# A change to a kernel

A Trainium2 kernel in Tile. Each change is traced through the code before it is run; then its result is given, and at the end why.

## The inputs

From the reference program:

~~~python
D_MODEL = 1024
BATCH = 1
SEQ = 1024
DEPTH = 1
N_MIXERS = 2
N_ATTN_LAYERS = (DEPTH + N_MIXERS - 1) // N_MIXERS
N_FOURIER_LAYERS = DEPTH // N_MIXERS
N_DIFF_HEADS = 8
DIFF_HEAD_DIM = D_MODEL // N_DIFF_HEADS // 2
DIFF_V_DIM = 2 * DIFF_HEAD_DIM
Q_BLOCK = 128
N_FOURIER_GROUPS = 4
FOURIER_GROUP_DIM = D_MODEL // N_FOURIER_GROUPS
N_EXPERT_GROUPS = 4
EXPERTS_PER_GROUP = 4
N_EXPERTS = N_EXPERT_GROUPS * EXPERTS_PER_GROUP
EXPERT_TOP_K = 2
D_EXPERT = D_MODEL // 2
N_ADA = 6
ADA_INIT_SCALE = 0.5
EPS = 1e-6
kernel_name = "hybrid_diffattn_fnet_hmoe_adaln"
_drawn_inputs = setup_inputs
def setup_inputs(seed: int = 0) -> dict:
    key = jax.random.key(seed)
    ks = jax.random.split(key, 24)
    D = D_MODEL
    def nrm(k, shape, scale):
        return jax.random.normal(k, shape, jnp.float32) * scale
    return {
        "x": nrm(ks[0], (BATCH, SEQ, D), 1.0),
        "c": nrm(ks[1], (BATCH, D), 1.0),
        "ada_w": nrm(ks[2], (DEPTH, D, N_ADA * D), ADA_INIT_SCALE * D ** -0.5),
        "ada_b": nrm(ks[3], (DEPTH, N_ADA * D), 0.02),
        "norm_mix": 1.0 + nrm(ks[4], (DEPTH, D), 0.02),
        "norm_ffn": 1.0 + nrm(ks[5], (DEPTH, D), 0.02),
        "attn_w_in": nrm(ks[6], (N_ATTN_LAYERS, D, 3 * D), D ** -0.5),
        "attn_lam_q1": nrm(ks[7], (N_ATTN_LAYERS, DIFF_HEAD_DIM), 0.1),
        "attn_lam_k1": nrm(ks[8], (N_ATTN_LAYERS, DIFF_HEAD_DIM), 0.1),
        "attn_lam_q2": nrm(ks[9], (N_ATTN_LAYERS, DIFF_HEAD_DIM), 0.1),
        "attn_lam_k2": nrm(ks[10], (N_ATTN_LAYERS, DIFF_HEAD_DIM), 0.1),
        "attn_subln": 1.0 + nrm(ks[11], (N_ATTN_LAYERS, DIFF_V_DIM), 0.02),
        "attn_w_out": nrm(ks[12], (N_ATTN_LAYERS, N_DIFF_HEADS * DIFF_V_DIM, D), (N_DIFF_HEADS * DIFF_V_DIM) ** -0.5),
        "fourier_w_in": nrm(ks[13], (N_FOURIER_LAYERS, D, D), D ** -0.5),
        "fourier_w_out": nrm(ks[14], (N_FOURIER_LAYERS, D, D), D ** -0.5),
        "router_group_w": nrm(ks[15], (DEPTH, D, N_EXPERT_GROUPS), D ** -0.5),
        "router_group_b": nrm(ks[16], (DEPTH, N_EXPERT_GROUPS), 0.01),
        "router_expert_w": nrm(ks[17], (DEPTH, D, N_EXPERT_GROUPS, EXPERTS_PER_GROUP), D ** -0.5),
        "router_expert_b": nrm(ks[18], (DEPTH, N_EXPERT_GROUPS, EXPERTS_PER_GROUP), 0.01),
        "expert_w_gate": nrm(ks[19], (DEPTH, N_EXPERTS, D, D_EXPERT), D ** -0.5),
        "expert_w_up": nrm(ks[20], (DEPTH, N_EXPERTS, D, D_EXPERT), D ** -0.5),
        "expert_w_down": nrm(ks[21], (DEPTH, N_EXPERTS, D_EXPERT, D), D_EXPERT ** -0.5),
        "norm_final": 1.0 + nrm(ks[22], (D,), 0.02),
    }
def setup_inputs(seed=0):
    import zlib
    import numpy as np
    out = dict(_drawn_inputs(seed))
    spreads = {}
    factors = {'norm_mix': 8.0,
     'norm_ffn': 5.288,
     'attn_lam_q1': 41.56,
     'attn_lam_k1': 60.744,
     'attn_lam_q2': 8.0,
     'attn_lam_k2': 8.0,
     'attn_subln': 7.882,
     'router_group_b': 8.0,
     'router_expert_b': 8.0,
     'norm_final': 8.038}
    for name, (base, spread) in spreads.items():
        noise = np.random.default_rng([zlib.crc32(name.encode()), seed]).standard_normal(out[name].shape)
        drawn = base * np.exp(spread * noise) if base else spread * noise
        out[name] = __import__('jax').numpy.asarray(drawn.astype(out[name].dtype))
    for name, factor in factors.items():
        out[name] = (out[name] * factor).astype(out[name].dtype)
    return out
~~~

## The kernel

This version passes the check below. Parts that the changes do not touch are left out, as marked.

~~~python
import concourse.bass as bass
import concourse.tile as tile
from concourse import mybir
F32 = mybir.dt.float32
F32R = mybir.dt.float32r
BF = mybir.dt.bfloat16
F16 = mybir.dt.float16
I32 = mybir.dt.int32
AF = mybir.ActivationFunctionType
OP = mybir.AluOpType
AX = mybir.AxisListType
PSUM = bass.MemoryType.PSUM
DRAM = bass.MemoryType.DRAM
P = 128
S = 1024
D = 1024
KT = D // P
TB = S // P
H = 8
DH = 64
G = 4
E = 4
NE = G * E
F = 512
EPS = 1e-6
LAM_INIT = 0.2
PAD_ROWS = P
def f(ap):
    return ap.bitcast(F32)
def build(tc, x, c, ada_w, ada_b, norm_mix, norm_ffn, w_in, lq1, lk1, lq2, lk2, subln, w_out,
# ... lines 31 to 37 left out
    def bcast(row):
        return row.to_broadcast([P, row.shape[-1]])
    const = tc.alloc_tile_pool(name="const", bufs=1)
    dram = tc.alloc_tile_pool(name="dram", bufs=1, space=DRAM)
    od = dram.tile([H, P, S], F32, name="od")
    h2d = dram.tile([S + PAD_ROWS, D], F32, name="h2d")
    accd = dram.tile([S + PAD_ROWS, D], F32, name="accd")
    modd = dram.tile([4, D], F32, name="modd")
# ... lines 46 to 48 left out
    ident = const.tile([P, P], F32, name="ident")
    ones = const.tile([P, P], F32, name="ones")
    onesm = const.tile([P, P], F32, name="onesm")
    epst = const.tile([P, 1], F32, name="epst")
    cols = const.tile([P, 40], F32, name="cols")
    scol = const.tile([P, KT], F32, name="scol")
    shcol = const.tile([P, KT], F32, name="shcol")
    gcol = const.tile([P, 1], F32, name="gcol")
    nlam = const.tile([P, 1], F32, name="nlam")
    L = const.tile([P, TB, 20], F32, name="L")
    hpool = tc.alloc_tile_pool(name="hT", bufs=1)
    hH = hpool.tile([P, KT, S], F32R, name="hH", tag="hH")
    hL = hpool.tile([P, KT, S], F32R, name="hL", tag="hL")
    wpool = tc.alloc_tile_pool(name="w", bufs=2)
    WB = 2
    negd_pool = tc.alloc_tile_pool(name="negd", bufs=1)
    negd = negd_pool.tile([P, 1920], F16, name="negd")
    ps = tc.alloc_tile_pool(name="ps", bufs=1, space=PSUM)
    st = tc.alloc_tile_pool(name="start", bufs=1)
    def ps_s():
        return ps.tile([P, S], F32, name="S", bufs=2)
    def ps_mm():
        return ps.tile([P, 512], F32, name="mm", bufs=2)
    def ps_tp():
        return ps.tile([P, 4, P], F32, name="tp")
    def ps_av():
        return ps.tile([P, 512], F32, name="av")
    LD = 16
    def ld_tile():
        return st.tile([P, D], F32, name="ld", bufs=LD)
    crow = st.tile([8, P], F32, name="crow")
# ... lines 80 to 85 left out
    rows = st.tile([32, P], F32, name="rows")
# ... lines 87 to 89 left out
    NQ = 4
    QC = D // NQ
    KQ = KT // NQ
    adv = ada_w[:, 0:2 * D].rearrange("(k p) (j n) -> p k j n", p=P, j=2)
    aw = {}
    def load_aw(qt):
        for kh in range(0, KT, 2):
            a = ld_tile().rearrange("p (k j n) -> p k j n", k=2, j=2)
            for j in range(2):
                nc.sync.dma_start(a[:, :, j], adv[:, kh:kh + 2, j, qt * QC:(qt + 1) * QC])
            for i in range(2):
                aw[qt, kh + i] = a[:, i]
    Q, K, V = {}, {}, {}
    WS = {}
    def load_raw_w(h, m, raw=None):
        if raw is None:
            raw = wpool.tile([P, KT, P], F32, name="wraw", bufs=2)
        n0 = m * D + h * P
        nc.sync.dma_start(raw, w_in[:, :, n0:n0 + P])
        return raw
    def split_w(h, m, raw, pool=None, eng=nc.gpsimd):
        nb = 1 if pool else 2
        wh = (pool or wpool).tile([P, KT, P], F32R, name="wh", bufs=nb)
        wl = (pool or wpool).tile([P, KT, P], F32R, name="wl", bufs=nb)
        nc.scalar.copy(wh, raw)
        eng.tensor_tensor(wl, raw, f(wh), op=OP.subtract)
        WS[h, m] = (wh, wl)
    def load_split(h, m):
        split_w(h, m, load_raw_w(h, m))
# ... lines 119 to 121 left out
    idn = st.tile([P, P], F32, name="idn")
    nc.gpsimd.iota(idn, pattern=[[-1, P]], base=0, channel_multiplier=1, allow_small_or_imprecise_dtypes=True)
# ... lines 124 to 127 left out
    nc.gpsimd.iota(negd, pattern=[[-1, 1920]], base=896, channel_multiplier=1, allow_small_or_imprecise_dtypes=True)
    condc = const.tile([P, KT], F32, name="condc")
    cond = st.tile([P, KT], F32, name="cond")
# ... lines 131 to 134 left out
    xT = st.tile([P, KT, S], F32, name="xT")
    ss = st.tile([P, TB], F32, name="ss")
    rst = st.tile([P, TB], F32, name="rst")
    def square(t):
        nc.scalar.activation(ps_s(), xb[t], AF.Square, accum_out=ss[:, t:t + 1])
    def macc_step(qt, k):
        a = aw[qt, k]
        if k == 0:
            MA[qt] = st.tile([P, 2, QC], F32, name="macc", bufs=1)
            nc.vector.tensor_scalar(MA[qt], a, condc[:, 0:1], None, op0=OP.mult)
        else:
            nc.vector.scalar_tensor_tensor(MA[qt], a, condc[:, k:k + 1], MA[qt], op0=OP.mult, op1=OP.add)
    MA = {}
# ... lines 148 to 162 left out
        nc.scalar.activation(r, r, AF.Exp, scale=-0.5)
# ... lines 164 to 210 left out
    def chain_mm(pq, h, m, ch, k):
        wh, wl = WS[h, m]
        n = slice(ch * 512, (ch + 1) * 512)
        for i, (w, t) in enumerate(((wh, hH), (wh, hL), (wl, hH))):
            nc.tensor.matmul(pq, w[:, k], t[:, k, n], start=(k == 0 and i == 0), stop=(k == KT - 1 and i == 2))
            yield
    def quarter_chains(qt, ms, at=None):
        for k in range(qt * KQ, (qt + 1) * KQ):
            if at and k == qt * KQ + 1:
                at()
            for i in range(3):
                for m, ch in ms:
                    wh, wl = WS[0, m]
                    w, t = ((wh, hH), (wl, hH), (wh, hL))[i]
                    nc.tensor.matmul(chains[m, ch], w[:, k], t[:, k, ch * 512:(ch + 1) * 512],
                                     start=(k == 0 and i == 0), stop=(k == KT - 1 and i == 2))
# ... lines 227 to 229 left out
    for k in range(KT):
        macc_step(0, k)
    split_w(0, 2, wr[2], st, nc.vector)
    mod_quarter(0)
    for qt in range(NQ):
        if qt + 1 < NQ:
            quarter_chains(qt, order, lambda: mod_quarter(qt + 1))
        else:
            quarter_chains(qt, order[:3])
            quarter_chains(qt, order[3:])
    nc.vector.tensor_scalar(gcol, cols[:, 32:33], 1.0 - LAM_INIT, None, op0=OP.mult)
    lamv = st.tile([P, 4, DH], F32, name="lamv")
    for i, a in enumerate((lq1, lk1, lq2, lk2)):
        nc.sync.dma_start(lamv[:, i], bcast(a))
    lsum = st.tile([P, 2], F32, name="lsum")
    for i in range(2):
        lj = st.tile([P, DH], F32, name="lj")
        nc.vector.tensor_tensor(lj, lamv[:, 2 * i], lamv[:, 2 * i + 1], op=OP.mult)
        nc.vector.tensor_reduce(lsum[:, i:i + 1], lj, axis=AX.X, op=OP.add)
    nc.scalar.activation(lsum, lsum, AF.Exp)
    nc.vector.tensor_tensor(nlam, lsum[:, 1:2], lsum[:, 0:1], op=OP.subtract)
    nc.vector.tensor_scalar(nlam, nlam, LAM_INIT, None, op0=OP.subtract)
    zr = st.tile([P, 256], F32, name="zr")
    nc.gpsimd.memset(zr, 0.0)
    for i in range(4):
        nc.sync.dma_start(h2d[S:S + PAD_ROWS, i * 256:(i + 1) * 256], zr)
        nc.sync.dma_start(accd[S:S + PAD_ROWS, i * 256:(i + 1) * 256], zr)
    st.release()
    at = tc.alloc_tile_pool(name="attn", bufs=1, reuse_waits="tile")
    def evac_q(h, ch, pq):
        sc = DH ** -0.5 * 2.0 ** (h + 1)
        a = at.tile([P, 2, 512], F32R, name="Q", bufs=3)
        nc.scalar.activation(a[0:64, 0], pq[0:64], AF.Copy, scale=sc)
        nc.scalar.activation(a[64:128, 1], pq[64:128], AF.Copy, scale=sc)
        nc.vector.scalar_tensor_tensor(a[64:128, 0], pq[0:64], sc, f(a[0:64, 0]), op0=OP.mult, op1=OP.subtract)
        nc.vector.scalar_tensor_tensor(a[0:64, 1], pq[64:128], sc, f(a[64:128, 1]), op0=OP.mult, op1=OP.subtract)
        Q[h, ch] = a
    def evac_k(h, ch, pk):
        if ch == 0:
            K[h, 0] = at.tile([P, 3, S], F32R, name="K", bufs=2)
        b = K[h, ch] = K[h, 0]
        n = slice(ch * 512, (ch + 1) * 512)
        nc.scalar.copy(b[:, 0, n], pk)
        if h == 0:
            nc.scalar.copy(b[64:128, 1, n], pk[0:64])
            nc.scalar.copy(b[0:64, 2, n], pk[64:128])
        nc.vector.tensor_tensor(b[0:64, 1, n], pk[0:64], f(b[0:64, 0, n]), op=OP.subtract)
        nc.vector.tensor_tensor(b[64:128, 2, n], pk[64:128], f(b[64:128, 0, n]), op=OP.subtract)
        if h:
            nc.gpsimd.tensor_copy(b[64:128, 1, n], f(b[0:64, 0, n]))
            nc.gpsimd.tensor_copy(b[0:64, 2, n], f(b[64:128, 0, n]))
    def evac_v(h, ch, pv):
        vt = at.tile([P, 512], F32, name="vt")
        nc.scalar.copy(vt, pv)
        return vt
    def finish_v(h, ch, vt):
        pt = ps_mm()
        for i in range(4):
            nc.tensor.transpose(pt[:, i * P:(i + 1) * P], vt[:, i * P:(i + 1) * P], ident)
            yield
        v = at.tile([P, 2, 512], F32R, name="V", bufs=4)
        nc.scalar.copy(v[:, 0], pt)
        nc.vector.tensor_tensor(v[:, 1], pt, f(v[:, 0]), op=OP.subtract)
        V[h, ch] = v
    def mm_gen(h, m, ch):
        pq = ps_mm()
        for k in range(KT):
            yield from chain_mm(pq, h, m, ch, k)
        return pq
# ... lines 299 to 324 left out
    def fill(n):
        while n > 0 and fill_q and fill_q[0][0] <= now[0]:
            try:
                next(fill_q[0][1])
                n -= 1
            except StopIteration:
                fill_q.pop(0)
    def until(d, key):
        while key not in d:
            fill(1)
    def qk(h, qb):
# ... lines 336 to 342 left out
        es, rs = [], []
# ... lines 344 to 353 left out
        for m in range(2):
            e = at.tile([P, S], F32, name="E", bufs=4)
            mn = at.tile([P, 1], F32, name="mn", bufs=4)
# ... lines 357 to 359 left out
            sm = at.tile([P, 1], F32, name="sm", bufs=4)
            nc.scalar.activation(e, e, AF.Exp, bias=mn, scale=-1.0, accum_out=sm)
            r = at.tile([P, 1], F32, name="r", bufs=4)
# ... lines 363 to 365 left out
        r2 = at.tile([P, 1], F32, name="r2", bufs=4)
        nc.scalar.activation(es[0], es[0], AF.Copy, scale=rs[0])
        nc.vector.tensor_tensor(r2, rs[1], nlam, op=OP.mult)
        nc.vector.scalar_tensor_tensor(es[0], es[1], r2, es[0], op0=OP.mult, op1=OP.add)
        return es[0]
    AT = {}
    def tr(h, qb, a, kk):
        if qb % 2 == 0 and kk == 0:
            AT[h, qb // 2] = (at.tile([P, KT, 256], F32R, name="aH", bufs=2),
                              at.tile([P, KT, 256], F32R, name="aL", bufs=2))
# ... lines 376 to 381 left out
        with tc.high_priority(offset=60):
            nc.scalar.copy(th[:, kk * 4:kk * 4 + 4, q], pt)
            nc.vector.tensor_tensor(tl[:, kk * 4:kk * 4 + 4, q], pt, f(th[:, kk * 4:kk * 4 + 4, q]), op=OP.subtract)
    def av(h, qp):
# ... lines 386 to 396 left out
        sq = at.tile([P, 256], F32, name="sq", bufs=2)
        nc.scalar.activation(sq, o, AF.Square)
        return h, qp, po, sq
    def av_norm(h, qp, po, sq):
        o = po[:, 0:256]
        ms = po[:, 256:512]
        nc.tensor.matmul(ms, onesm, sq, start=True, stop=True)
        nc.scalar.activation(sq, ms, AF.Ln, bias=epst)
        nc.scalar.activation(sq, sq, AF.Exp, scale=-0.5)
        on = at.tile([P, 256], F32, name="on", bufs=2)
        nc.vector.scalar_tensor_tensor(on, o, gcol, sq, op0=OP.mult, op1=OP.mult)
        nc.sync.dma_start(od[h, :, qp * 256:(qp + 1) * 256], on)
    def mod_gen():
        for j in range(8):
            c0 = 2 * D + j * 512
            acc = at.tile([P, 512], F32, name="macc2")
            aws = []
            for k in range(KT):
                a = at.tile([P, 512], F32, name="aw2", bufs=2)
# ... lines 416 to 421 left out
            bb = at.tile([1, 512], F32, name="bb", tag="aw2", bufs=2)
# ... lines 423 to 427 left out
    A = {}
    q1 = ps_av()
    for k in range(KT):
        for _ in chain_mm(q1, 0, 0, 1, k):
# ... lines 432 to 439 left out
    for ch in range(2):
        for _ in finish_v(0, ch, v0[ch]):
            pass
    evac_q(0, 1, q1)
    start_order.__exit__(None, None, None)
    tc.no_sync_barrier()
    def post_consts():
        cst = at.tile([P, 3, D], F32, name="K", bufs=2)
        g1b, sh2b, s2b = (cst[:, i] for i in range(3))
        nfb = at.tile([P, D], F32, name="V", bufs=4)
        nc.sync.dma_start(g1b, bcast(modd[0:1]))
        nc.sync.dma_start(sh2b, bcast(modd[1:2]))
        nc.sync.dma_start(s2b, bcast(modd[2:3]))
        nc.sync.dma_start(nfb, bcast(norm_ffn))
        nc.vector.scalar_tensor_tensor(s2b, s2b, 1.0, nfb, op0=OP.add, op1=OP.mult)
        return g1b, sh2b, s2b
    def router_bias():
        srow = at.tile([8, P], F32, name="srow", tag="on", bufs=2)
        nc.sync.dma_start(srow, modd[1:2].rearrange("b (k p) -> (b k) p", p=P))
        pt = ps_tp().rearrange("p a b -> p (a b)")
        nc.tensor.transpose(pt[:, 0:8], srow, ident[0:8, 0:8])
        shc = at.tile([P, KT], F32, name="shc", tag="sq", bufs=2)
        nc.vector.tensor_copy(shc, pt[:, 0:8])
        sw = at.tile([P, KT, 20], F32, name="sw", tag="on", bufs=2)
        nc.vector.tensor_tensor(sw, wr20, shc[:, :, None].to_broadcast([P, KT, 20]), op=OP.mult)
        pb = ps_tp().rearrange("p a b -> p (a b)")[:, 0:20]
        for k in range(KT):
            nc.tensor.matmul(pb, ones, sw[:, k], start=(k == 0), stop=(k == KT - 1))
        nc.vector.tensor_tensor(br20, br20, pb, op=OP.add)
    WO = []
    def load_wo(h):
        if not WO:
            WO.append(hpool.tile([P, H, D], F32R, name="woH", tag="hH"))
            WO.append(hpool.tile([P, H, D], F32R, name="woL", tag="hL"))
        wr = wpool.tile([P, D], F32, name="wraw", bufs=2)
        nc.sync.dma_start(wr, w_out[:, h])
        nc.scalar.copy(WO[0][:, h], wr)
        nc.gpsimd.tensor_tensor(WO[1][:, h], wr, f(WO[0][:, h]), op=OP.subtract)
    def post_gen(cst):
        g1b, sh2b, s2b = cst
        st = {}
        def load(t):
            tk = slice(t * P, (t + 1) * P)
            orw = wpool.tile([P, H, P], F32, name="wraw", bufs=2)
            nc.sync.dma_start(orw, od.rearrange("h p t -> p h t")[:, :, tk])
            oH = wpool.tile([P, H, P], F32R, name="wh", bufs=2)
            oL = wpool.tile([P, H, P], F32R, name="wl", bufs=2)
            nc.scalar.copy(oH, orw)
            nc.vector.tensor_tensor(oL, orw, f(oH), op=OP.subtract)
            st[t] = [oH, oL]
        def chunk(t, n):
            oH, oL = st[t][:2]
            ns = slice(n * 512, (n + 1) * 512)
            py = ps_mm()
            for h in range(H):
                for s, (w, wt) in enumerate(((oH, WO[0]), (oH, WO[1]), (oL, WO[0]))):
                    nc.tensor.matmul(py, w[:, h], wt[:, h, ns], start=(h == 0 and s == 0), stop=(h == H - 1 and s == 2))
                    yield
            a, xt, sq, rst = st[t][2:6]
            nc.vector.tensor_tensor(a[:, ns], py, g1b[:, ns], op=OP.mult)
            nc.vector.tensor_tensor(xt[:, ns], xt[:, ns], a[:, ns], op=OP.add)
            nc.vector.tensor_tensor(a[:, ns], xt[:, ns], s2b[:, ns], op=OP.mult)
            nc.scalar.activation(py, xt[:, ns], AF.Square, accum_out=sq[:, n:n + 1])
            if n == 0:
                nc.scalar.activation(sq[:, 0:1], sq[:, 0:1], AF.Identity, scale=1.0 / D, bias=epst)
            else:
                nc.scalar.activation(rst, sq[:, 1:2], AF.Ln, scale=1.0 / D, bias=sq[:, 0:1])
                nc.scalar.activation(rst, rst, AF.Exp, scale=-0.5)
                nc.sync.dma_start(accd[t * P:(t + 1) * P], xt)
        def trans(t, kk, pt=None):
            a = st[t][2]
            if kk == 0:
                st[t].append(at.tile([P, KT, P], F32, name="Q", bufs=3))
            h2T = st[t][6]
            if pt is None:
                pt = ps_tp() if kk == 0 else ps_av().rearrange("p (a b) -> p a b", b=P)
            for i in range(4):
                k = kk * 4 + i
                nc.tensor.transpose(pt[:, i], a[:, k * P:(k + 1) * P], ident)
                yield
            nc.scalar.copy(h2T[:, kk * 4:kk * 4 + 4], pt)
        def write_h2(t):
            a, rst = st[t][2], st[t][5]
            nc.vector.scalar_tensor_tensor(a, a, rst, sh2b, op0=OP.mult, op1=OP.add)
            nc.sync.dma_start(h2d[t * P:(t + 1) * P], a)
        def router(t, ks, pl):
            h2T = st[t][6]
            for k in ks:
                nc.tensor.matmul(pl, h2T[:, k], wr20[:, k], start=(k == 0), stop=(k == KT - 1))
                yield
            if k == KT - 1:
                nc.vector.scalar_tensor_tensor(L[:, t], pl, st[t][5], br20, op0=OP.mult, op1=OP.add)
        def pl_tp():
            return ps_tp().rearrange("p a b -> p (a b)")[:, 0:20]
        load(0)
        for t in range(TB):
            if t + 1 < TB:
                while now[0] < 7 * 8 + 2 * ((t + 1) // 2) + 4 and now[0] < 64:
                    yield
                load(t + 1)
            tg, nb = ("V", 4) if t % 2 else ("Q", 3)
            xt = at.tile([P, D], F32, name="xt", tag="V", bufs=4)
            nc.sync.dma_start(xt, x[t * P:(t + 1) * P])
            st[t] += [at.tile([P, D], F32, name="hrow", tag=tg, bufs=nb), xt,
                      const.tile([P, 2], F32, name="s2", bufs=2), const.tile([P, 1], F32, name="r2", bufs=2)]
            yield from chunk(t, 0)
            if t == 0:
                router_bias()
            if t:
                yield from trans(t - 1, 0)
                yield from trans(t - 1, 1)
            if t < TB - 1:
                yield from chunk(t, 1)
                if t:
                    yield from router(t - 1, range(KT), pl_tp())
                    write_h2(t - 1)
        t = TB - 1
        last_order = tc.manual_schedule(engines={mybir.EngineType.Activation, mybir.EngineType.DVE})
        last_order.__enter__()
        write_h2(t - 1)
        c1 = chunk(t, 1)
        for _ in range(12):
            next(c1)
        yield from trans(t, 0, ps_s()[:, 0:512].rearrange("p (a b) -> p a b", b=P))
        yield from router(t - 1, range(KT), pl_tp())
        for _ in range(11):
            next(c1)
        pl = ps_s()[:, 0:20]
        yield from router(t, range(4), pl)
        for _ in c1:
            pass
        yield from trans(t, 1)
        yield from router(t, range(4, KT), pl)
        write_h2(t)
        last_order.__exit__(None, None, None)
    wr20 = const.tile([P, KT, 20], F32, name="wr20")
    nc.sync.dma_start(wr20[:, :, 0:4], rgw[0].rearrange("(k p) g -> p k g", p=P))
    nc.sync.dma_start(wr20[:, :, 4:20], rew[0].rearrange("(k p) g e -> p k (g e)", p=P))
    br20 = const.tile([P, 20], F32, name="br20")
    nc.sync.dma_start(br20[:, 0:4], bcast(rgb))
    nc.sync.dma_start(br20[:, 4:20], bcast(reb.rearrange("b g e -> b (g e)")))
    seq = [(h, qb) for h in range(H) for qb in range(8)]
    for h in range(1, H):
        fill_q.append(((h - 1) * 8 + (h > 1), gens.get(h) or qkv_gen(h)))
    mods = mod_gen()
    pend = None
    norm_pend = None
    for i, (h, qb) in enumerate(seq):
# ... lines 588 to 590 left out
        if h == H - 1 and qb in (2, 3):
            for j in range(4):
                load_wo((qb - 2) * 4 + j)
            if qb == 3:
                cst = post_consts()
                fill_q.append((7 * 8 + 4, post_gen(cst)))
        if i + 1 < len(seq):
            A[seq[i + 1]] = qk(*seq[i + 1])
# ... lines 599 to 610 left out
        if i >= 2:
            for _ in range(2 if i % 4 == 0 else 1):
                next(mods, None)
        if qb % 2 == 1:
            pend = (h, qb // 2)
# ... lines 616 to 620 left out
    fill(1 << 30)
    at.release()
    ps.release()
    negd_pool.release()
    wpool.release()
    hpool.release()
    mp = tc.alloc_tile_pool(name="moe", bufs=1, reuse_waits="tile")
    mps = tc.alloc_tile_pool(name="moep", bufs=1, space=PSUM, reuse_waits="tile")
    mw = tc.alloc_tile_pool(name="moew", bufs=1, reuse_waits="tile")
    WP = {}
    NP = 12
    NSLOT = 16
    HP = 100
    NRAW = 8
    SPL = (0, 0, 0, 0, 40, 50, 60, 70, 80, 90, 100, 110)
    RAW = {}
    def load_raw(e, i):
        raw = mw.tile([P, 1024], F32, name="wraw", bufs=NRAW)
        if i < 8:
            src = (wg if i % 2 == 0 else wu)[0, e].rearrange("(k p) n -> p k n", p=P)
            hf, kk = i // 4, (i // 2) % 2
            nc.sync.dma_start(raw.rearrange("p (k n) -> p k n", k=4),
                              src[:, kk * 4:kk * 4 + 4, hf * 256:hf * 256 + 256])
        else:
            nc.sync.dma_start(raw, wd[0, e, (i - 8) * P:(i - 7) * P])
        RAW[e, i] = raw
    def split_piece(e, i):
        raw = RAW.pop((e, i))
        high = mw.tile([P, 1024], F32R, name="whi", bufs=NSLOT)
        low = mw.tile([P, 1024], F32R, name="wlo", bufs=NSLOT)
        nc.scalar.copy(high, raw)
        (nc.gpsimd if i in (2, 3) else nc.vector).tensor_tensor(low, raw, f(high), op=OP.subtract)
        WP[e, i] = (high, low)
    nraw, nsplit = [0], [0]
    def raw_to(n):
        while nraw[0] < min(n, NE * NP):
            load_raw(*divmod(nraw[0], NP))
            nraw[0] += 1
    def split_to(n):
        while nsplit[0] < min(n, NE * NP):
            split_piece(*divmod(nsplit[0], NP))
            nsplit[0] += 1
            raw_to(nsplit[0] + NRAW)
    raw_to(NRAW)
    split_to(NSLOT - NP)
    iop = mp.tile([P, P], F32, name="iop", tag="xa")
    nc.gpsimd.iota(iop, pattern=[[1, P]], base=0, channel_multiplier=-1, allow_small_or_imprecise_dtypes=True)
    scr2 = mp.tile([P, D], F32, name="scr2", tag="xb")
    ut = scr2[:, 256:320].bitcast(BF)
    nc.vector.tensor_scalar(ut, iop, 0.0, None, op0=OP.is_gt)
    ob = scr2[:, 320:384].bitcast(BF)
    nc.vector.memset(ob, 1.0)
    io1 = mp.tile([P, 2 * P], BF, name="io1")
    nc.gpsimd.iota(io1, pattern=[[1, 2 * P]], base=1, channel_multiplier=0, allow_small_or_imprecise_dtypes=True)
    pri = mp.tile([P, 4], F32, name="pri")
    nc.gpsimd.iota(pri, pattern=[[-1, 4]], base=4, channel_multiplier=0, allow_small_or_imprecise_dtypes=True)
    pj = mp.tile([P, 1], F32, name="pj")
    nc.gpsimd.iota(pj, pattern=[[0, 1]], base=S, channel_multiplier=1, allow_small_or_imprecise_dtypes=True)
    njn = mp.tile([P, 1], F32, name="njn")
    nc.gpsimd.iota(njn, pattern=[[0, 1]], base=0, channel_multiplier=-1, allow_small_or_imprecise_dtypes=True)
    g2b = mp.tile([P, D], F32, name="g2b")
    nc.scalar.dma_start(g2b, bcast(modd[3:4]))
    v = nc.vector
    scr = mp.tile([P, D], F32, name="scr", tag="yo")
    used = [0]
    def rtile(n, *shape, dt=F32):
        m = 1
        for d in shape:
            m *= d
        w = m if dt == F32 else m // 2
        a = scr[:, used[0]:used[0] + w]
        used[0] += w
        assert used[0] <= D
        if dt != F32:
            a = a.bitcast(dt)
        if len(shape) == 1:
            return a
        names = ["d%d" % i for i in range(len(shape))]
        return a.rearrange("p (%s) -> p %s" % (" ".join(names), " ".join(names)),
                           **{k: d for k, d in zip(names[1:], shape[1:])})
    prib = pri[:, None, :].to_broadcast([P, TB, 4])
    def onehot_max(name, src, mx):
        v.tensor_reduce(mx, src, axis=AX.X, op=OP.max)
        o = rtile(name, TB, 4)
        wm = rtile(name + "w", TB)
        v.tensor_tensor(o, src, mx[:, :, None].to_broadcast([P, TB, 4]), op=OP.is_equal)
        v.tensor_tensor(o, o, prib, op=OP.mult)
        v.tensor_reduce(wm, o, axis=AX.X, op=OP.max)
        v.tensor_tensor(o, o, wm[:, :, None].to_broadcast([P, TB, 4]), op=OP.is_equal)
        return o
    gl = L[:, :, 0:4]
    el = L[:, :, 4:20].rearrange("p t (g e) -> p t g e", g=G)
    gmax = rtile("gmax", TB)
    oG = onehot_max("oG", gl, gmax)
    ge = rtile("ge", TB, 4)
    v.tensor_tensor(ge, gl, gmax[:, :, None].to_broadcast([P, TB, 4]), op=OP.subtract)
    nc.scalar.activation(ge, ge, AF.Exp)
    gw = rtile("gw", TB)
    v.tensor_reduce(gw, ge, axis=AX.X, op=OP.add)
    v.reciprocal(gw, gw)
    oGb = oG[:, :, :, None].to_broadcast([P, TB, G, E])
    t16 = rtile("t16", TB, G, E)
    v.tensor_tensor(t16, el, oGb, op=OP.mult)
    es = rtile("es", TB, E)
    v.tensor_reduce(es, t16.rearrange("p t g e -> p t e g"), axis=AX.X, op=OP.add)
    m1 = rtile("m1", TB)
    o1 = onehot_max("o1", es, m1)
    lim = rtile("lim", TB, E)
    v.tensor_scalar(lim, o1, 0.5, -3.0e38, op0=OP.subtract, op1=OP.mult)
    v.tensor_tensor(es, es, lim, op=OP.min)
    m2 = rtile("m2", TB)
    o2 = onehot_max("o2", es, m2)
    d2 = rtile("d2", TB)
    v.tensor_tensor(d2, m2, m1, op=OP.subtract)
    nc.scalar.activation(d2, d2, AF.Exp)
    w1 = rtile("w1", TB)
    v.tensor_scalar(w1, d2, 1.0, None, op0=OP.add)
    v.reciprocal(w1, w1)
    v.tensor_tensor(w1, w1, gw, op=OP.mult)
    v.tensor_tensor(d2, d2, w1, op=OP.mult)
    ew = rtile("ew", TB, E)
    t4 = rtile("t4", TB, E)
    v.tensor_tensor(ew, o1, w1[:, :, None].to_broadcast([P, TB, E]), op=OP.mult)
    v.tensor_tensor(t4, o2, d2[:, :, None].to_broadcast([P, TB, E]), op=OP.mult)
    v.tensor_tensor(ew, ew, t4, op=OP.add)
    v.tensor_tensor(t4, o1, o2, op=OP.add)
    gates = rtile("gates", TB, G, E)
    v.tensor_tensor(gates, oGb, ew[:, :, None, :].to_broadcast([P, TB, G, E]), op=OP.mult)
    mk = rtile("mk", TB, G, E)
    v.tensor_tensor(mk, oGb, t4[:, :, None, :].to_broadcast([P, TB, G, E]), op=OP.mult)
    mkb = rtile("mkb", TB, NE, dt=BF)
    v.tensor_copy(mkb, mk.rearrange("p t g e -> p t (g e)"))
    ppos = mps.tile([P, TB, NE], F32, name="idx")
    nc.tensor.matmul(ppos, ut, mkb, start=True, stop=False)
    for t in range(TB - 1):
        nc.tensor.matmul(ppos[:, t + 1:], ob, mkb[:, t:t + 1].to_broadcast([P, TB - 1 - t, NE]),
                         start=False, stop=(t == TB - 2))
    pos1 = mp.tile([P, TB, NE], F32, name="pos1")
    v.scalar_tensor_tensor(pos1, ppos, 1.0, mk.rearrange("p t g e -> p t (g e)"), op0=OP.add, op1=OP.mult)
    pcnt = mps.tile([P, NE], F32, name="idx")
    for t in range(TB):
        nc.tensor.matmul(pcnt, ob, mkb[:, t], start=(t == 0), stop=(t == TB - 1))
    cnt = mp.tile([P, NE], I32, name="cnt")
    v.tensor_copy(cnt, pcnt)
    aux = mp.tile([P, TB, NE, 6], BF, name="aux")
    ti = scr2[:, 0:P].rearrange("p (t e) -> p t e", t=TB)
    nc.gpsimd.iota(ti, pattern=[[0, TB], [0, NE]], base=0, channel_multiplier=1,
                   allow_small_or_imprecise_dtypes=True)
    v.tensor_copy(aux[:, :, :, 0], ti)
    ti2 = scr2[:, P:2 * P].rearrange("p (t e) -> p t e", t=TB)
    nc.gpsimd.iota(ti2, pattern=[[P, TB], [0, NE]], base=-S, channel_multiplier=0,
                   allow_small_or_imprecise_dtypes=True)
    v.tensor_copy(aux[:, :, :, 1], ti2)
    v.memset(aux[:, :, :, 2], 1.0)
    gr = gates.rearrange("p t g e -> p t (g e)")
    for i in range(3):
        v.tensor_copy(aux[:, :, :, 3 + i], gr)
        if i < 2:
            v.tensor_tensor(gr, gr, aux[:, :, :, 3 + i], op=OP.subtract)
    def slots(e, nb, base=None):
        eng = nc.gpsimd if base is None else v
        oh = mp.tile([P, TB, 2 * P], BF, name="oh")
        n = nb * P
        if base is None:
            for t in range(TB):
                eng.tensor_scalar(oh[:, t, :n], io1[:, :n], pos1[:, t, e:e + 1], None, op0=OP.is_equal)
        else:
            for t in range(TB):
                v.tensor_scalar(oh[:, t, :n], io1[:, :n], base, pos1[:, t, e:e + 1], op0=OP.add, op1=OP.is_equal)
        return oh
    def slots_mm(e, nb, oh):
        pi = mps.tile([P, 2, 6], F32, name="idx")
        for b in range(nb):
            for t in range(TB):
                nc.tensor.matmul(pi[:, b], oh[:, t, b * P:(b + 1) * P], aux[:, t, e], start=(t == 0), stop=(t == TB - 1))
        ax = mp.tile([P, 2, 6], F32, name="ax", bufs=2)
        v.tensor_copy(ax[:, :nb], pi[:, :nb])
        tt = mp.tile([P, 2, 4], F32, name="tt", bufs=4)
        idx = mp.tile([P, 2], I32, name="ix", bufs=4)
        v.tensor_scalar(tt[:, :nb, 0], ax[:, :nb, 2], njn, pj, op0=OP.mult, op1=OP.add)
        v.tensor_tensor(tt[:, :nb, 1], ax[:, :nb, 0], ax[:, :nb, 1], op=OP.add)
        v.tensor_tensor(idx[:, :nb], tt[:, :nb, 0], tt[:, :nb, 1], op=OP.add)
        v.tensor_tensor(tt[:, :nb, 2], ax[:, :nb, 3], ax[:, :nb, 4], op=OP.add)
        v.tensor_tensor(tt[:, :nb, 3], tt[:, :nb, 2], ax[:, :nb, 5], op=OP.add)
        return idx, tt
    def gather(idx, b, tag):
        xg = mp.tile([P, D], F32, name="xg" + tag, tag=tag)
        nc.gpsimd.indirect_dma_start(out=xg, out_offset=None, in_=h2d,
                                     in_offset=bass.IndirectOffsetOnAxis(ap=idx[:, b:b + 1], axis=0))
        return xg
    def xpose(xg, XT=None):
        if XT is None:
            XT = mp.tile([P, 2, KT, P], F32R, name="XT", bufs=2)
        for kk in range(2):
            pt = mps.tile([P, 4, P], F32, name="xt", bufs=2)
            for i in range(4):
                k = kk * 4 + i
                nc.tensor.transpose(pt[:, i], xg[:, k * P:(k + 1) * P], ident)
                yield
            r = slice(kk * 4, kk * 4 + 4)
            with tc.high_priority(offset=HP):
                nc.scalar.copy(XT[:, 0, r], pt)
                v.tensor_tensor(XT[:, 1, r], pt, f(XT[:, 0, r]), op=OP.subtract)
        return XT
    def run(g):
        try:
            while True:
                next(g)
        except StopIteration as r:
            return r.value
    def block(e, XT, idx, tt, b, hooks=()):
        hooks = list(hooks)
        count = [0]
        py = [mps.tile([P, 512], F32, name="py%d" % i) for i in range(2)]
        def step():
            while hooks and hooks[0][0] <= count[0]:
                hooks.pop(0)[1]()
            count[0] += 1
        def gu(hf):
            pg = mps.tile([P, 2, 256], F32, name="gu", bufs=2)
            for k in range(KT):
                for xi, wi in ((0, 0), (0, 1), (1, 0)):
                    for i in range(2):
                        step()
                        nc.tensor.matmul(pg[:, i], XT[:, xi, k], WP[e, hf * 4 + (k // 4) * 2 + i][wi].rearrange("p (k n) -> p k n", k=4)[:, k % 4],
                                         start=(k == 0 and xi == 0 and wi == 0 and i == 0),
                                         stop=(k == KT - 1 and xi == 1 and i == 1), skip_group_check=True)
                        yield
            sl = mp.tile([P, 256], F32, name="sl")
            with tc.high_priority(offset=HP):
                nc.scalar.activation(sl, pg[:, 0], AF.Silu)
                v.scalar_tensor_tensor(sl, sl, tt[:, b, 3:4], pg[:, 1], op0=OP.mult, op1=OP.mult)
            return sl
        def hid(sl):
            ph = mps.tile([P, 2, P], F32, name="tp")
            for i in range(2):
                nc.tensor.transpose(ph[:, i], sl[:, i * P:(i + 1) * P], ident)
            hT = mp.tile([P, 2, 2, P], F32R, name="hid", bufs=2)
            with tc.high_priority(offset=HP):
                nc.scalar.copy(hT[:, 0], ph)
                v.tensor_tensor(hT[:, 1], ph, f(hT[:, 0]), op=OP.subtract)
            return hT
        def down(hf, hT):
            for n in range(2):
                ns = slice(n * 512, (n + 1) * 512)
                for i in range(2):
                    for xi, wi in ((0, 0), (0, 1), (1, 0)):
                        step()
                        nc.tensor.matmul(py[n], hT[:, xi, i], WP[e, 8 + hf * 2 + i][wi][:, ns],
                                         start=(hf == 0 and i == 0 and xi == 0 and wi == 0),
                                         stop=(hf == 1 and i == 1 and xi == 1), skip_group_check=True)
        s0 = run(gu(0))
        g1 = gu(1)
        for _ in range(20):
            next(g1)
        h0 = hid(s0)
        s1 = run(g1)
        down(0, h0)
        h1 = hid(s1)
        for count[0] in (200, 201):
            step()
        down(1, h1)
        yo = mp.tile([P, D], F32, name="yo")
        v.tensor_tensor(yo[:, 0:512], py[0], g2b[:, 0:512], op=OP.mult)
        nc.scalar.copy(yo[:, 512:1024], py[1])
        nc.gpsimd.tensor_tensor(yo[:, 512:1024], yo[:, 512:1024], g2b[:, 512:1024], op=OP.mult)
        nc.gpsimd.indirect_dma_start(out=accd, out_offset=bass.IndirectOffsetOnAxis(ap=idx[:, b:b + 1], axis=0),
                                     in_=yo, in_offset=None, compute_op=OP.add)
    ns = {0: slots_mm(0, 2, slots(0, 2))}
    XG = {(0, 0): gather(ns[0][0], 0, "xa"), (0, 1): gather(ns[0][0], 1, "xb")}
    ns[1] = slots_mm(1, 2, slots(1, 2))
    XT = run(xpose(XG[0, 0]))
    XG[1, 0] = gather(ns[1][0], 0, "xa")
    bs = mp.tile([P, 1], F32, name="bs")
    moe_order = tc.manual_schedule(engines={mybir.EngineType.Activation, mybir.EngineType.DVE})
    moe_order.__enter__()
    cnts = [nc.values_load(cnt[0:1, e:e + 1], min_val=0, max_val=S) for e in range(NE)]
    for e in range(NE):
        idx, tt = ns[e]
        n = cnts[e]
        hooks = []
        if e + 1 < NE:
            xp = [None]
            def xpose_half(e=e, xp=xp):
                if xp[0] is None:
                    xp[0] = xpose(XG[e + 1, 0])
                    for _ in range(4):
                        next(xp[0])
                else:
                    xp[0] = run(xp[0])
            hooks += [(90, xpose_half), (200, xpose_half)]
        if e + 2 < NE:
            oh = slots(e + 2, 2)
            def smm(e=e, oh=oh):
                ns[e + 2] = slots_mm(e + 2, 2, oh)
            def gat(e=e):
                XG[e + 2, 0] = gather(ns[e + 2][0], 0, "xa")
            hooks += [(107, smm), (201, gat)]
        s0 = nsplit[0]
        for j in range(NP):
            hooks.append((SPL[j], lambda j=j: split_to(s0 + j + 1)))
        hooks.sort(key=lambda hk: hk[0])
        block(e, XT, idx, tt, 0, hooks)
        tc.no_sync_barrier()
        with tc.If(n > P):
            block(e, run(xpose(XG[e, 1], XT)), idx, tt, 1)
            tc.no_sync_barrier()
            with tc.If(n > 2 * P):
                v.memset(bs, float(2 * P))
                with tc.For_i(2 * P, n, P):
                    ix, tx = slots_mm(e, 1, slots(e, 1, base=bs))
                    xc = gather(ix, 0, "yo")
                    block(e, run(xpose(xc, XT)), ix, tx, 0)
                    v.tensor_scalar(bs, bs, float(P), None, op0=OP.add)
        if e + 1 < NE:
            XG[e + 1, 1] = gather(ns[e + 1][0], 1, "xb")
            XT = xp[0]
    moe_order.__exit__(None, None, None)
    mw.release()
    mps.release()
    mp.release()
    fp = tc.alloc_tile_pool(name="fin", bufs=3)
    nfin = fp.tile([P, D], F32, name="nfin", bufs=1)
    nc.scalar.dma_start(nfin, bcast(norm_final.rearrange("(b n) -> b n", b=1)))
    for t in range(TB):
        xa = fp.tile([P, D], F32, name="xa")
        nc.sync.dma_start(xa, accd[t * P:(t + 1) * P])
        jk = fp.tile([P, D], F32, name="jk")
        s3 = fp.tile([P, 1], F32, name="s3")
        nc.scalar.activation(jk, xa, AF.Square, accum_out=s3)
        nc.scalar.activation(s3, s3, AF.Ln, scale=1.0 / D, bias=epst)
        nc.scalar.activation(s3, s3, AF.Exp, scale=-0.5)
# ... lines 953 to 958 left out
_INS = ["x", "c", "ada_w", "ada_b", "norm_mix", "norm_ffn", "attn_w_in", "attn_lam_q1", "attn_lam_k1",
        "attn_lam_q2", "attn_lam_k2", "attn_subln", "attn_w_out", "router_group_w", "router_group_b",
        "router_expert_w", "router_expert_b", "expert_w_gate", "expert_w_up", "expert_w_down", "norm_final"]
def kernel(**inputs):
# ... lines 963 to 967 left out
    for name in _INS:
        a = np.ascontiguousarray(inputs[name])
        arrays["in_" + name] = a
        args.append(nc.dram_tensor("in_" + name, a.shape, mybir.dt.from_np(a.dtype), kind="ExternalInput").ap())
    o = nc.dram_tensor("out_0", (1, S, D), F32, kind="ExternalOutput").ap()
# ... lines 973 to 977 left out
~~~

## The check

Each version is built for the chip and then run in the instruction-level simulator with its race detector on. The run must end, and the outputs must be finite and agree with the reference within bounds. A version can fail by a data race, a semaphore race, a deadlock, NaN or inf, wrong values, a read of memory that it has not written, or a refusal by the build. The simulator fills memory that was never written with NaN and refuses most reads of bytes that still belong to an earlier tile. Tile gives a tile its slot at its first write; tiles of one tag take their slots in the order in which the code first writes them, while other ready work may be reordered; a deadlock over slots is found when the kernel is built.

## Change 1, to the kernel above

~~~diff
--- before.py
+++ after.py
@@ -256,6 +256,8 @@
         nc.sync.dma_start(accd[S:S + PAD_ROWS, i * 256:(i + 1) * 256], zr)
     st.release()
     at = tc.alloc_tile_pool(name="attn", bufs=1, reuse_waits="tile")
+    for tag, w, nb in (("Q", D, 3), ("K", 3 * S, 2), ("V", D, 4)):
+        at.tile([P, w], F32R, name=tag, bufs=nb)
     def evac_q(h, ch, pq):
         sc = DH ** -0.5 * 2.0 ** (h + 1)
         a = at.tile([P, 2, 512], F32R, name="Q", bufs=3)
@@ -466,6 +468,7 @@
         for k in range(KT):
             nc.tensor.matmul(pb, ones, sw[:, k], start=(k == 0), stop=(k == KT - 1))
         nc.vector.tensor_tensor(br20, br20, pb, op=OP.add)
+    moe_order = tc.manual_schedule(engines={mybir.EngineType.Activation, mybir.EngineType.DVE})
     WO = []
     def load_wo(h):
         if not WO:
@@ -554,24 +557,23 @@
                     yield from router(t - 1, range(KT), pl_tp())
                     write_h2(t - 1)
         t = TB - 1
-        last_order = tc.manual_schedule(engines={mybir.EngineType.Activation, mybir.EngineType.DVE})
-        last_order.__enter__()
+        moe_order.__enter__()
         write_h2(t - 1)
         c1 = chunk(t, 1)
         for _ in range(12):
             next(c1)
         yield from trans(t, 0, ps_s()[:, 0:512].rearrange("p (a b) -> p a b", b=P))
         yield from router(t - 1, range(KT), pl_tp())
-        for _ in range(11):
-            next(c1)
+        for _ in c1:
+            yield
         pl = ps_s()[:, 0:20]
         yield from router(t, range(4), pl)
-        for _ in c1:
-            pass
         yield from trans(t, 1)
         yield from router(t, range(4, KT), pl)
-        write_h2(t)
-        last_order.__exit__(None, None, None)
+        a = st[t][2]
+        nc.scalar.activation(a, a, AF.Copy, scale=st[t][5])
+        nc.gpsimd.tensor_tensor(a, a, sh2b, op=OP.add)
+        nc.sync.dma_start(h2d[t * P:(t + 1) * P], a)
     wr20 = const.tile([P, KT, 20], F32, name="wr20")
     nc.sync.dma_start(wr20[:, :, 0:4], rgw[0].rearrange("(k p) g -> p k g", p=P))
     nc.sync.dma_start(wr20[:, :, 4:20], rew[0].rearrange("(k p) g e -> p k (g e)", p=P))
@@ -634,6 +636,9 @@
     NRAW = 8
     SPL = (0, 0, 0, 0, 40, 50, 60, 70, 80, 90, 100, 110)
     RAW = {}
+    for tag, dt, nb, skip in (("wlo", F32R, NSLOT, 1), ("whi", F32R, NSLOT, 10), ("wraw", F32, NRAW, 1)):
+        for _ in range(skip):
+            mw.tile([P, 1024], dt, name=tag, bufs=nb)
     def load_raw(e, i):
         raw = mw.tile([P, 1024], F32, name="wraw", bufs=NRAW)
         if i < 8:
@@ -645,12 +650,16 @@
             nc.sync.dma_start(raw, wd[0, e, (i - 8) * P:(i - 7) * P])
         RAW[e, i] = raw
     def split_piece(e, i):
-        raw = RAW.pop((e, i))
+        split_hi(e, i)
+        split_lo(e, i)
+    def split_hi(e, i):
         high = mw.tile([P, 1024], F32R, name="whi", bufs=NSLOT)
         low = mw.tile([P, 1024], F32R, name="wlo", bufs=NSLOT)
-        nc.scalar.copy(high, raw)
-        (nc.gpsimd if i in (2, 3) else nc.vector).tensor_tensor(low, raw, f(high), op=OP.subtract)
+        nc.scalar.copy(high, RAW[e, i])
         WP[e, i] = (high, low)
+    def split_lo(e, i):
+        high, low = WP[e, i]
+        (nc.gpsimd if i in (2, 3) else nc.vector).tensor_tensor(low, RAW.pop((e, i)), f(high), op=OP.subtract)
     nraw, nsplit = [0], [0]
     def raw_to(n):
         while nraw[0] < min(n, NE * NP):
@@ -662,7 +671,6 @@
             nsplit[0] += 1
             raw_to(nsplit[0] + NRAW)
     raw_to(NRAW)
-    split_to(NSLOT - NP)
     iop = mp.tile([P, P], F32, name="iop", tag="xa")
     nc.gpsimd.iota(iop, pattern=[[1, P]], base=0, channel_multiplier=-1, allow_small_or_imprecise_dtypes=True)
     scr2 = mp.tile([P, D], F32, name="scr2", tag="xb")
@@ -708,77 +716,92 @@
         v.tensor_reduce(wm, o, axis=AX.X, op=OP.max)
         v.tensor_tensor(o, o, wm[:, :, None].to_broadcast([P, TB, 4]), op=OP.is_equal)
         return o
+    def first_max(name, src, mx):
+        v.tensor_reduce(mx, src, axis=AX.X, op=OP.max)
+        o = rtile(name, TB, 4)
+        wm = rtile(name + "w", TB)
+        v.tensor_tensor(o, src, mx[:, :, None].to_broadcast([P, TB, 4]), op=OP.is_equal)
+        yield o
+        v.tensor_tensor(o, o, prib, op=OP.mult)
+        v.tensor_reduce(wm, o, axis=AX.X, op=OP.max)
+        yield
+        v.tensor_tensor(o, o, wm[:, :, None].to_broadcast([P, TB, 4]), op=OP.is_equal)
+        yield
+    aux = mp.tile([P, TB, NE, 6], BF, name="aux")
+    ti = scr2[:, 0:P].rearrange("p (t e) -> p t e", t=TB)
+    nc.gpsimd.iota(ti, pattern=[[0, TB], [0, NE]], base=0, channel_multiplier=1,
+                   allow_small_or_imprecise_dtypes=True)
+    nc.gpsimd.tensor_copy(aux[:, :, :, 0], ti)
+    ti2 = scr2[:, P:2 * P].rearrange("p (t e) -> p t e", t=TB)
+    nc.gpsimd.iota(ti2, pattern=[[P, TB], [0, NE]], base=-S, channel_multiplier=0,
+                   allow_small_or_imprecise_dtypes=True)
+    nc.gpsimd.tensor_copy(aux[:, :, :, 1], ti2)
+    nc.gpsimd.memset(aux[:, :, :, 2], 1.0)
     gl = L[:, :, 0:4]
     el = L[:, :, 4:20].rearrange("p t (g e) -> p t g e", g=G)
-    gmax = rtile("gmax", TB)
-    oG = onehot_max("oG", gl, gmax)
+    gmax, gw, m1, m2, d2, w1 = (rtile(n, TB) for n in ("gmax", "gw", "m1", "m2", "d2", "w1"))
+    fm = first_max("oG", gl, gmax)
+    oG = next(fm)
     ge = rtile("ge", TB, 4)
     v.tensor_tensor(ge, gl, gmax[:, :, None].to_broadcast([P, TB, 4]), op=OP.subtract)
     nc.scalar.activation(ge, ge, AF.Exp)
-    gw = rtile("gw", TB)
-    v.tensor_reduce(gw, ge, axis=AX.X, op=OP.add)
-    v.reciprocal(gw, gw)
+    next(fm)
+    next(fm)
     oGb = oG[:, :, :, None].to_broadcast([P, TB, G, E])
     t16 = rtile("t16", TB, G, E)
     v.tensor_tensor(t16, el, oGb, op=OP.mult)
+    v.tensor_scalar(ut, iop, 0.0, None, op0=OP.is_gt)
     es = rtile("es", TB, E)
     v.tensor_reduce(es, t16.rearrange("p t g e -> p t e g"), axis=AX.X, op=OP.add)
-    m1 = rtile("m1", TB)
-    o1 = onehot_max("o1", es, m1)
+    v.tensor_reduce(gw, ge, axis=AX.X, op=OP.add)
+    fm = first_max("o1", es, m1)
+    o1 = next(fm)
+    v.reciprocal(gw, gw)
+    next(fm)
+    next(fm)
     lim = rtile("lim", TB, E)
     v.tensor_scalar(lim, o1, 0.5, -3.0e38, op0=OP.subtract, op1=OP.mult)
     v.tensor_tensor(es, es, lim, op=OP.min)
-    m2 = rtile("m2", TB)
-    o2 = onehot_max("o2", es, m2)
-    d2 = rtile("d2", TB)
+    fm = first_max("o2", es, m2)
+    o2 = next(fm)
     v.tensor_tensor(d2, m2, m1, op=OP.subtract)
     nc.scalar.activation(d2, d2, AF.Exp)
-    w1 = rtile("w1", TB)
+    next(fm)
+    v.memset(ob, 1.0)
+    next(fm)
+    t4 = rtile("t4", TB, E)
+    v.tensor_tensor(t4, o1, o2, op=OP.add)
     v.tensor_scalar(w1, d2, 1.0, None, op0=OP.add)
-    v.reciprocal(w1, w1)
-    v.tensor_tensor(w1, w1, gw, op=OP.mult)
-    v.tensor_tensor(d2, d2, w1, op=OP.mult)
-    ew = rtile("ew", TB, E)
-    t4 = rtile("t4", TB, E)
-    v.tensor_tensor(ew, o1, w1[:, :, None].to_broadcast([P, TB, E]), op=OP.mult)
-    v.tensor_tensor(t4, o2, d2[:, :, None].to_broadcast([P, TB, E]), op=OP.mult)
-    v.tensor_tensor(ew, ew, t4, op=OP.add)
-    v.tensor_tensor(t4, o1, o2, op=OP.add)
-    gates = rtile("gates", TB, G, E)
-    v.tensor_tensor(gates, oGb, ew[:, :, None, :].to_broadcast([P, TB, G, E]), op=OP.mult)
-    mk = rtile("mk", TB, G, E)
-    v.tensor_tensor(mk, oGb, t4[:, :, None, :].to_broadcast([P, TB, G, E]), op=OP.mult)
     mkb = rtile("mkb", TB, NE, dt=BF)
-    v.tensor_copy(mkb, mk.rearrange("p t g e -> p t (g e)"))
+    v.tensor_tensor(mkb.rearrange("p t (g e) -> p t g e", g=G), oGb, t4[:, :, None, :].to_broadcast([P, TB, G, E]),
+                    op=OP.mult)
     ppos = mps.tile([P, TB, NE], F32, name="idx")
     nc.tensor.matmul(ppos, ut, mkb, start=True, stop=False)
     for t in range(TB - 1):
         nc.tensor.matmul(ppos[:, t + 1:], ob, mkb[:, t:t + 1].to_broadcast([P, TB - 1 - t, NE]),
                          start=False, stop=(t == TB - 2))
+    v.reciprocal(w1, w1)
+    v.tensor_tensor(w1, w1, gw, op=OP.mult)
+    v.tensor_tensor(d2, d2, w1, op=OP.mult)
     pos1 = mp.tile([P, TB, NE], F32, name="pos1")
-    v.scalar_tensor_tensor(pos1, ppos, 1.0, mk.rearrange("p t g e -> p t (g e)"), op0=OP.add, op1=OP.mult)
+    v.scalar_tensor_tensor(pos1, ppos, 1.0, mkb, op0=OP.add, op1=OP.mult)
     pcnt = mps.tile([P, NE], F32, name="idx")
     for t in range(TB):
         nc.tensor.matmul(pcnt, ob, mkb[:, t], start=(t == 0), stop=(t == TB - 1))
     cnt = mp.tile([P, NE], I32, name="cnt")
-    v.tensor_copy(cnt, pcnt)
-    aux = mp.tile([P, TB, NE, 6], BF, name="aux")
-    ti = scr2[:, 0:P].rearrange("p (t e) -> p t e", t=TB)
-    nc.gpsimd.iota(ti, pattern=[[0, TB], [0, NE]], base=0, channel_multiplier=1,
-                   allow_small_or_imprecise_dtypes=True)
-    v.tensor_copy(aux[:, :, :, 0], ti)
-    ti2 = scr2[:, P:2 * P].rearrange("p (t e) -> p t e", t=TB)
-    nc.gpsimd.iota(ti2, pattern=[[P, TB], [0, NE]], base=-S, channel_multiplier=0,
-                   allow_small_or_imprecise_dtypes=True)
-    v.tensor_copy(aux[:, :, :, 1], ti2)
-    v.memset(aux[:, :, :, 2], 1.0)
+    gates = rtile("gates", TB, G, E)
     gr = gates.rearrange("p t g e -> p t (g e)")
-    for i in range(3):
-        v.tensor_copy(aux[:, :, :, 3 + i], gr)
-        if i < 2:
-            v.tensor_tensor(gr, gr, aux[:, :, :, 3 + i], op=OP.subtract)
-    def slots(e, nb, base=None):
-        eng = nc.gpsimd if base is None else v
+    def gate_parts():
+        ew = rtile("ew", TB, E)
+        v.tensor_tensor(ew, o1, w1[:, :, None].to_broadcast([P, TB, E]), op=OP.mult)
+        v.tensor_tensor(t4, o2, d2[:, :, None].to_broadcast([P, TB, E]), op=OP.mult)
+        v.tensor_tensor(ew, ew, t4, op=OP.add)
+        v.tensor_tensor(gates, oGb, ew[:, :, None, :].to_broadcast([P, TB, G, E]), op=OP.mult)
+        for i in range(3):
+            v.tensor_copy(aux[:, :, :, 3 + i], gr)
+            if i < 2:
+                v.tensor_tensor(gr, gr, aux[:, :, :, 3 + i], op=OP.subtract)
+    def slots(e, nb, base=None, eng=nc.gpsimd):
         oh = mp.tile([P, TB, 2 * P], BF, name="oh")
         n = nb * P
         if base is None:
@@ -886,14 +909,23 @@
         nc.gpsimd.tensor_tensor(yo[:, 512:1024], yo[:, 512:1024], g2b[:, 512:1024], op=OP.mult)
         nc.gpsimd.indirect_dma_start(out=accd, out_offset=bass.IndirectOffsetOnAxis(ap=idx[:, b:b + 1], axis=0),
                                      in_=yo, in_offset=None, compute_op=OP.add)
-    ns = {0: slots_mm(0, 2, slots(0, 2))}
+    oh = slots(0, 2, eng=v)
+    v.tensor_copy(cnt, pcnt)
+    gate_parts()
+    ns = {0: slots_mm(0, 2, oh)}
     XG = {(0, 0): gather(ns[0][0], 0, "xa"), (0, 1): gather(ns[0][0], 1, "xb")}
-    ns[1] = slots_mm(1, 2, slots(1, 2))
+    oh = slots(1, 2, eng=v)
+    for i in range(NRAW):
+        split_hi(0, i)
+    for i in range(NRAW):
+        split_lo(0, i)
+    nsplit[0] = NRAW
+    raw_to(2 * NRAW)
     XT = run(xpose(XG[0, 0]))
+    ns[1] = slots_mm(1, 2, oh)
     XG[1, 0] = gather(ns[1][0], 0, "xa")
+    split_to(NP)
     bs = mp.tile([P, 1], F32, name="bs")
-    moe_order = tc.manual_schedule(engines={mybir.EngineType.Activation, mybir.EngineType.DVE})
-    moe_order.__enter__()
     cnts = [nc.values_load(cnt[0:1, e:e + 1], min_val=0, max_val=S) for e in range(NE)]
     for e in range(NE):
         idx, tt = ns[e]
@@ -916,9 +948,8 @@
             def gat(e=e):
                 XG[e + 2, 0] = gather(ns[e + 2][0], 0, "xa")
             hooks += [(107, smm), (201, gat)]
-        s0 = nsplit[0]
         for j in range(NP):
-            hooks.append((SPL[j], lambda j=j: split_to(s0 + j + 1)))
+            hooks.append((SPL[j], lambda j=j, e=e: split_to(NP * e + NSLOT - NP + j + 1)))
         hooks.sort(key=lambda hk: hk[0])
         block(e, XT, idx, tt, 0, hooks)
         tc.no_sync_barrier()
~~~

### Trace

1. Hunks in order.
- After `at` opens: one unwritten tile each of tags Q, K, V.
- `moe_order` is created early, entered where `last_order` was, and exited only after the expert loop.
- Tail of `post_gen`: `c1` is drained before `router(t, range(4))`; `write_h2(7)` becomes ACT scale, GpSimd add, DMA to `h2d`.
- `mw`: unwritten tiles, 1 wlo, 10 whi, 1 wraw.
- `split_piece` splits into `split_hi` and `split_lo`; `split_to(4)` is removed.
- `first_max` generator; `aux` columns 0..2 move up onto GpSimd; routing is interleaved; `ut`, `ob` are written twice; `mk` is dropped; `gate_parts` added; `slots` takes `eng`.
- Prologue: 8 `split_hi`, 8 `split_lo`, `raw_to(16)`, `split_to(12)`.
- Hook targets become `12e+4+j+1`.

2. Unwritten tiles. A tile gets its slot at its first write, so these hold none. Do they grow the tags? Q: 1024 fp32 = 4 KiB, equal to [P,2,512]. K: 12 KiB, equal to [P,3,S]. V: 4 KiB. The `mw` ones are 4 KiB with the same `bufs`. No tag grows. How the builder releases a tile with no accessor: the Trainium skill does not say.

3. Tail order. `chunk` yields 8×3 = 24 times; 12 are taken, then `for _ in c1` takes 12 more and runs the epilogue, writing `a[:, 512:]` and `rst`. `trans(7,0)` reads `a[:, 0:512]`, written in `chunk(7,0)`. `router(7, range(4))` reads `h2T[:, 0:4]`; `trans(7,1)` writes 4:8 before `range(4, KT)`. The two `ps_s()` tiles fit bufs=2. The in-place `activation(a, a, Copy, scale=rst)` follows both transposes in the code, and Tile tracks that write-after-read. GpSimd's operands `a` and `sh2b` are SBUF. The value is still a·rst+sh2b. The lines around `fill` (599–610, 616–620) are left out; the old code also yielded inside its manual region.

4. Manual order now spans the pool releases. ACT and DVE follow code order, so an ACT/DVE wait must not be on something written later on its own engine, or on work that depends on that. ACT's first MoE work is the `ge` and `d2` Exp, then `split_hi`. DVE starts with `ut`, needing `iop` from GpSimd, which needs only the space of the released pools, whose last users precede it. No backward wait here.

5. `first_max`. First `next` returns `o` after the equality; two more `next` calls run the priority multiply and the final equality. `ge` needs only `gmax`. `t16` follows both `next(fm)`; `lim` follows both for `o1`; `t4 = o1+o2` follows the last for `o2`. `d2` needs `m2`, written in the first segment. `gw` is reduced, then inverted, before `w1*gw`. `mkb` holds 0/1, exact in bf16. `gate_parts` overwrites `t4` after `mkb` read it. `scr` use drops by the 128 columns of `mk`, so the assert holds. The second writes of `ut`, `ob` repeat the same values before the matmuls.

6. `aux`. GpSimd iotas write `scr2[:, 0:256]`; `ut`/`ob` occupy 256:384, disjoint. The Trainium skill, GPSIMD Engine Reference, warns that consecutive Pool instructions do not order cores; here each copy reads the partitions its own core wrote, and Tile tracks the dependency too. Values 0..127 and multiples of 128 are exact in bf16. Columns 3..5 are written in `gate_parts()` before `slots_mm(0, 2, oh)`.

7. Tag `idx` in PSUM, one slot: `ppos`, `pcnt`, `pi`. `pcnt` waits on the `pos1` read; `pi` waits on `tensor_copy(cnt, pcnt)`, now placed before `slots_mm`. Tag `yo`: `scr` is last read in `gate_parts`, before any `yo`. Tag `oh`, one slot: oh(1) on DVE waits for the expert-0 matmuls, earlier in code; oh(2) on GpSimd waits for `slots_mm(1)`. Tag `xa`: `iop` is released after the second `ut` write; `XG[1,0]` waits on `xpose(XG[0,0])`, earlier. All close.

8. Prologue splits. Raw 0..7 fill NRAW = 8; `split_hi` reads `RAW[e,i]`, `split_lo` pops it. `raw_to(16)` waits on those releases. `split_to(12)` splits 8..11 and loads raw up to 19: 16..19 take the slots of 8..11. Raw 12..19 are live. whi/wlo hold 12 of 16.

9. Hooks, e = 0. Targets 5..16. j ≤ 7 are no-ops; at counts 80, 90, 100, 110 pieces 12..15 are split, reaching 16 live. For e = 1: target 17 at count 0 splits piece 16. For e = 15: capped at 192. In the old code `s0` was 4 at e = 0 and 12e+4 after, so the targets agree for every e.

10. Does the `If` still find expert e's weights? At the end of block e, pieces 12e..12e+15 are written: 16 slots, and pieces 12e..12e+11 are read again in `tc.If(n > P)`. Within block e, pieces 12e+4..12e+15 need 12 new slots, from expert e−1's 12 pieces, released after its `If`, which precedes in code. The count is exactly 16, provided the unwritten tiles take no slot, which step 2 settles. Each slot reused in block e is thus from expert e−1 or earlier.

11. Raw slots in block 0: splitting piece 12 calls `raw_to(21)`, and raw 20 takes the slot just popped. Same pattern as every later expert.

12. `low` is now created in `split_hi` and first written in `split_lo`; wlo tiles 0..7 are first written in code order, although pieces 2, 3 go through GpSimd. GpSimd's queue holds the gathers before them: `XG[0,1]` waits on `scr2` (last read by the `pcnt` matmuls) and `idx`, both earlier than `split_lo` on DVE. No cycle.

13. Gathers read `h2d`, whose last block now comes from the GpSimd add and the sync DMA; Tile tracks the DRAM tile as before. `slots(…, eng=v)` is a bf16 `tensor_scalar` with an fp32 pointer scalar, the form the `base` branch already builds on DVE, and the Trainium skill's DVE operand page says pointer scalars are converted on load.

14. Weighing. No printed line shows a race, stale read, wrong value or slot cycle. The riskiest new access is the early writing of whi/wlo/wraw beside the unwritten tiles; `split_to(NP * e + NSLOT - NP + j + 1)` keeps 16 live, which closes it. Remaining risk lies in the builder: unwritten tiles and a manual region across pool releases could be refused or deadlock. The forecast is a pass.

Verdict before the run: it passes the check (chance of passing: 66 in 100).

### Result

The version passed the check.

## Why change 1 passed

A near version deadlocked:

~~~text
DeadlockException: Deadlock detected!
Tile idx_7176 (needed by I-7177, InstMatmult from kernel.py::818) is waiting for a slot of tag 'idx' (without tag= or offset=, a tile's tag is its name) of pool 'moep' (bufs=1); all of that tag's slots are held by idx_7148.
Tile wraw_7252 (needed by I-7253, InstDMACopy from kernel.py::650) is waiting for a slot of tag 'wraw' (without tag= or offset=, a tile's tag is its name) of pool 'moew' (bufs=8); all of that tag's slots are held by wraw_7066, wraw_7068, wraw_7070, wraw_7072, wraw_7074, wraw_7076, wraw_7078, wraw_7080.
If the tiles on a line above must be live at the same time, raise bufs= for their tag or give some of them another tag.
[cut]
~~~

From that version to this one:

~~~diff
--- before.py
+++ after.py
@@ -911,8 +911,8 @@
                                      in_=yo, in_offset=None, compute_op=OP.add)
     oh = slots(0, 2, eng=v)
+    v.tensor_copy(cnt, pcnt)
     gate_parts()
     ns = {0: slots_mm(0, 2, oh)}
     XG = {(0, 0): gather(ns[0][0], 0, "xa"), (0, 1): gather(ns[0][0], 1, "xb")}
-    v.tensor_copy(cnt, pcnt)
     oh = slots(1, 2, eng=v)
     for i in range(NRAW):
~~~

The weakest place was the one-slot PSUM tag `idx` of pool `moep`, shared by `ppos`, `pcnt` and `pi`. The change enters `moe_order` in the tail of `post_gen`, so the whole MoE prologue now has DVE in code order; before the change that prologue stood outside the manual region and the copy directly followed the `pcnt` matmuls.

The rule comes from the code and the message: `pi` gets the slot only when `pcnt` is released, and the one reader of `pcnt` is `v.tensor_copy(cnt, pcnt)`. In this version that copy stands before `slots_mm(0, 2, oh)`, so the slot frees in time.

The near version had the copy after `slots_mm` and the two gathers. The message shows `idx_7176`, needed by matmul I-7177, waiting on `idx_7148`; counted from the hunk headers, line 818 is the matmul into `pi` in `slots_mm`, and the `idx` tile written just before the first `pi` is `pcnt`. The matmul into `pi` waits for the copy, the copy queues on DVE behind `v.tensor_copy(ax[:, :nb], pi[:, :nb])`, and that instruction waits for the matmul.

The `wraw_7252` line is likely a consequence: its 8 holders are freed by `split_lo`, 6 of whose 8 subtractions sit later on the blocked DVE queue. The pass covers the build and the simulator; a chip run is not run.

The trace in hindsight. Step 7 decided it: it named the one-slot `idx` tag and found `tensor_copy(cnt, pcnt)` placed before `slots_mm`, the line whose later position deadlocked the near version. Step 4 supplied the premise, DVE in code order.

Two details are false, and neither affects the result. Step 4 calls the `ge` Exp ACT's first MoE work, but `nc.scalar.dma_start(g2b, bcast(modd[3:4]))` is issued from ACT before it. Step 9 has piece 15 split at count 110, but the two `gu` halves and `down(0, h0)` take 48 + 48 + 12 steps, counts 0 to 107, so that hook fires at the step with count 200. Step 14 also ranked the early writes of whi/wlo/wraw as the riskiest, while the near version failed on `idx`.

Step 2 left the release of unwritten tiles open, step 3 rested partly on left-out lines around `fill`, and step 14 doubted the manual region across the pool releases. The pass settles these for the build and the simulator, along with step 10's count of 16 live pieces.

To carry over. When a change widens a manual-order region or moves the reader of a tile whose tag has one slot, check that this last reader comes, in that engine's code order, before any instruction that depends on the next tile of the same tag.
